# A change to a kernel

A Trainium2 kernel in raw Bass. Each change is traced through the code before it is run; then its result is given, and at the end why.

## The inputs

From the reference program:

~~~python
D_MODEL = 2048
BATCH = 1
SEQ = 256
DEPTH = 1
HEAD_DIM = 128
N_HEADS_A = 8
N_HEADS_B = 8
D_A = N_HEADS_A * HEAD_DIM
D_B = N_HEADS_B * HEAD_DIM
D_MIX = D_A + D_B
IDX_HEADS = 16
IDX_DIM = 64
DSA_TOPK_MAX = 256
MOBA_BLOCK = 256
MOBA_TOPK_MAX = 3
DSA_Q_CHUNK = 64
MOBA_Q_CHUNK = 16
RMS_EPS = 1e-6
NEG_INF = -1e30
COL_WIDTHS = [D_A, D_A, D_A, D_A,
              IDX_HEADS * IDX_DIM, IDX_DIM, IDX_HEADS,
              D_B, D_B, D_B, D_B]
D_IN = sum(COL_WIDTHS)
COL_SPLITS = [int(s) for s in np.cumsum(COL_WIDTHS)[:-1]]
D_MIX_2 = D_MODEL
RWKV_HEAD = 64
RWKV_WIDTH = D_MIX_2 // 2
RWKV_HEADS = RWKV_WIDTH // RWKV_HEAD
DECAY_LORA = 64
AAA_LORA = 64
GATE_LORA = 160
GN_EPS = 64e-5
QK_NOPE = 128
QK_ROPE = 64
V_HEAD = 128
MLA_WIDTH = D_MIX_2 - RWKV_WIDTH
MLA_HEADS = MLA_WIDTH // V_HEAD
Q_LORA = 512
KV_LORA = 512
ROPE_THETA = 10000.0
Q_BLOCK = 128
D_FF = 5632
CONV_W = 3
NORM_EPS = 1e-6
NEG_INF_2 = -1e30
D_IN_2 = sum(IN_SPLITS)
def setup_inputs(seed=0):
    out = dict(first_inputs(seed))
    for name, value in second_inputs(seed + 1).items():
        if name != "x":
            out[name + "_2"] = value
    return out
def setup_inputs(seed=0):
    import zlib
    import numpy as np
    out = dict(_drawn_inputs(seed))
    spreads = {}
    factors = {'b_ada': 5.589,
     'g_norm': 4.218,
     'q_norm_a': 8.0,
     'k_norm_a': 8.0,
     'k_norm_idx': 5.782,
     'q_norm_b': 8.0,
     'k_norm_b': 8.0,
     'rwkv_w2_2': 64.0,
     'rwkv_k_k_2': 27.481,
     'rwkv_gn_w_2': 16.184,
     'rwkv_gn_b_2': 45.61,
     'mla_q_norm_g_2': 8.0,
     'mla_kv_norm_g_2': 5.574,
     'ffn_conv_b_2': 27.61,
     'rwkv_k_a_2': 5.085,
     'rwkv_r_k_2': 3.729,
     'ffn_norm_g_2': 7.636}
    for name, (base, spread) in spreads.items():
        noise = np.random.default_rng([zlib.crc32(name.encode()), seed]).standard_normal(out[name].shape)
        drawn = base * np.exp(spread * noise) if base else spread * noise
        out[name] = jnp.asarray(drawn.astype(out[name].dtype))
    for name, factor in factors.items():
        out[name] = (out[name] * factor).astype(out[name].dtype)
    return out
~~~

## The kernel

This version passes the check below. Parts that the changes do not touch are left out, as marked.

~~~python
from contextlib import ExitStack
import numpy as np
import concourse.bass as bass
from concourse import mybir
F32 = mybir.dt.float32
F32R = mybir.dt.float32r
I32 = mybir.dt.int32
ALU = mybir.AluOpType
ACT = mybir.ActivationFunctionType
AX_X = mybir.AxisListType.X
ds = bass.ds
P = 128
L = 256
TT = L // P
D = 2048
KT = D // P
DH = 128
HEADS = 8
D_A = HEADS * DH
IDX_HEADS, IDX_DIM, TOPK = 16, 64, 64
IDX_COL = 4 * D_A
KW_COL = IDX_COL + IDX_HEADS * IDX_DIM
KW = IDX_DIM + IDX_HEADS
B_COL = KW_COL + KW
# ... lines 25 to 27 left out
NSLOT = 4
PK = 4
PIECES = KT // PK
CH = 512
RW = 1024
NP_ = 8
N = 64
C = 64
# ... lines 36 to 41 left out
ROPE = 64
# ... lines 43 to 66 left out
        self.eng, self.sem, self.n, self.i, self.per = eng, sem, 0, None, 0
# ... lines 68 to 75 left out
    def link(self, ins):
        self.mark(ins)
        self.wait()
# ... lines 79 to 85 left out
        self.sem, self.names, self.at = sem, names, 0
# ... lines 87 to 92 left out
def build(nc, a, out):
    ctx = ExitStack()
    with ctx:
        def sb(name, *shape, dt=F32):
            return ctx.enter_context(nc.sbuf_tensor(name, [P, *shape], dt))
        def sem(name):
            return ctx.enter_context(nc.semaphore(name))
        BANK = [ctx.enter_context(nc.psum_tensor(f"bank{i}", [P, 512], F32)) for i in range(8)]
# ... lines 101 to 104 left out
        X = sb("X", 0, TT, D)
        WR = sb("WR", 4096, NSLOT, PK * CH)
        WL = sb("WL", 4096, NSLOT, PK * CH, dt=F32R)
        WH = sb("WH", 12288, 2, PK * CH, dt=F32R)
        HX = sb("HX", 16384, 2, KT, L, dt=F32R)
        HH, HL = HX[:, 0], HX[:, 1]
        CW = sb("CW", 16384, KT, 32)
        YR = sb("YR", 20480, 8, L)
        cols = sb("cols", 24576, 4 * P)
        ident = sb("ident", 25088, P)
        level0T = sb("level0T", 25216, P)[:]
        small = sb("small", 25344, 512)
# ... lines 117 to 125 left out
        def at(off, *shape):
            n = int(np.prod(shape))
            assert off + n <= ARENA, (off, n)
            v = arena[:, off:off + n]
            used[0] = off + n
            if len(shape) == 1:
                return v
            names = "abcd"[:len(shape)]
            return v.rearrange(f"p ({' '.join(names)}) -> p {' '.join(names)}",
                               **{m: s for m, s in zip(names[1:], shape[1:])})
        def col(name, j=0, n=1):
            g, row, _ = VEC[name]
            return cols[:, g * P + row + j:g * P + row + j + n]
        mod = small[:, 0:48]
        cs = small[:, 48:64]
        gs = small[:, 64:80]
        qgain = small[:, 80:84]
        ss = small[:, 84:86]
# ... lines 144 to 149 left out
        hrstd = small[:, 216:232]
        top8 = small[:, 232:248].rearrange("p (t e) -> p t e", t=TT)
        cnt = small[:, 248:250]
        need = small[:, 250:252]
        kss = small[:, 252:254]
        krstd = small[:, 254:256]
        V1 = at(0, 2, TT, D_A)
# ... lines 157 to 163 stand in the diff
        QI = at(19968, 8, L)
        S_sb = at(16896, 2, SPAN)
        Pr = at(17664, 2, SPAN)
        PTs = at(18432, 2, SPAN)
        KI = at(22016, TT, KW)
        KIT = at(23200, L)
        KIX = at(22176, TT, 2, P)
        KB = at(22688, 2, L)
        relu = at(23200, 2, CH)
# ... lines 173 to 184 stand in the diff
        RKV = at(0, 24, L)
        HWA, HG0, HG1 = (at(6144 + 256 * i, L) for i in range(3))
# ... lines 187 to 189 left out
        CQ = at(9472, 4, LORA)
        YM = at(9472, TT, 1024)
        KPE = at(11520, TT, ROPE)
        CT = at(11648, 8, L)
        QN = at(13696, HEADS, L)
        KN = at(15744, HEADS, L)
# ... lines 196 to 227 left out
        Zi = [[at(22528 + 512 * par + 256 * s_, 4, N) for s_ in range(2)] for par in range(2)]
        Vp = [[at(15360 + 512 * par + 256 * s_, 4, N) for s_ in range(2)] for par in range(2)]
        Xi, T2, P1, Us = ([at(16384 + 512 * i + 256 * s_, 4, N) for s_ in range(2)] for i in range(4))
        LM = [[at(18432 + 1280 * s_ + 256 * i, 4, N) for i in range(5)] for s_ in range(2)]
        ST = [at(20992 + 256 * s_, 4, N) for s_ in range(2)]
        RK = WR[:, 2, :].rearrange("p (f n) -> p f n", f=8)
        level = [masks[:, N * i:N * (i + 1)] for i in range(6)]
        block_tmp = level0T
        low_block, fold_tmp = masks[:, 768:896].rearrange("p (two n) -> p two n", two=2), masks[:, 896:960]
        upto_diag, below = low_block[:, 0, :], low_block[:, 1, :]
# ... lines 238 to 241 left out
        end_s = small[:, 264:296].rearrange("p (f c) -> p f c", c=NCH)
        mid_s = small[:, 296:328].rearrange("p (f c) -> p f c", c=NCH)
# ... lines 244 to 260 left out
        piece_in = [sem(f"piece_in{s}") for s in range(NSLOT)]
        piece_done = sem("piece_done")
        lo_ready_dve = sem("lo_ready_dve")
        half_done = sem("half_done")
        act_took, dve_took = sem("act_took"), sem("dve_took")
        x_in, params_in = sem("x_in"), sem("params_in")
        rows_clear, consts_set = sem("rows_clear"), sem("consts_set")
# ... lines 268 to 273 stand in the diff
        xT_ready, xT_taken = sem("xT_ready"), sem("xT_taken")
        kiT_taken, ki_ready = sem("kiT_taken"), sem("ki_ready")
        ki_var, ki_rstd, kix_ready, kixT_ready, kb_ready = map(sem, ["ki_var", "ki_rstd", "kix_ready", "kixT_ready", "kb_ready"])
# ... lines 277 to 283 left out
        row_took, bgate_in, c_in, cT_ready, x_scaled = map(sem, ["row_took", "bgate_in", "c_in", "cT_ready", "x_scaled"])
        x_updated = sem("x_updated")
        stored = sem("stored")
        hi_ready, lo_ready, ht_ready, a_ready, c_wide = map(
            sem, ["hi_ready", "lo_ready", "ht_ready", "a_ready", "c_wide"])
# ... lines 289 to 343 left out
        def attention_act(act, heads, base, S_sb, Pr, PTs, beside=lambda h: None):
            def exps(h):
# ... lines 346 to 348 left out
                for t, (c0, w) in enumerate(((0, P), (P, L))):
                    act.activation(Pr[:, h % 2, c0:c0 + w], S_sb[:, h % 2, c0:c0 + w], ACT.Exp,
                                   bias=nmax[:, 2 * h + t:2 * h + t + 1],
                                   accum_out=rowsum[:, 2 * h + t:2 * h + t + 1]).then_inc(probs_ready, 1)
            def turn(h):
# ... lines 354 to 356 left out
                act.activation(PTs[:, h % 2, :], BANK[2 + h % 2][:, 0:SPAN], ACT.Copy).then_inc(probsT_taken, 1)
# ... lines 358 to 364 left out
        def attention_dve(dve, own, heads, base, bias, coef, emit, S_sb, beside=lambda h: None):
# ... lines 366 to 391 left out
        PARAM_DMAS = len(PARAMS) + 1 + 3 + 1
# ... lines 393 to 402 stand in the diff
        n_c = n_wag + PIECES
        n_rkv = n_c + 3 * PIECES
        n_low = n_rkv + 6 * PIECES
        n_uq = n_low + 2
        n_ukv = n_uq + 4
        n_g2 = n_ukv + 4
        n_wo2 = n_g2 + 2
# ... lines 410 to 422 stand in the diff
            if n_wag <= n < n_wag + PIECES:
# ... lines 424 to 430 stand in the diff
        WO2_ORDER = [(c, q) for qs in ((2, 3), (0, 1)) for c in (0, 1) for q in qs] + [
# ... lines 432 to 436 left out
        def lows_before(n):
            split = [m for m in range(n) if not whole(m)]
            both = sum(shared(m) for m in split)
            return 2 * len(split) - both, both
        def low_part(eng, n, s, more, ready):
            w = (s, width_of(n), tiles_of(n))
            eng.wait_ge(hi_ready, more * 2 + (2 * nth(n) + s + 1))
            eng.tensor_tensor(half(WL, n % NSLOT, *w), half(WR, n % NSLOT, *w), half(WH, nth(n) % 2, *w),
                              ALU.subtract).then_inc(ready, 1)
# ... lines 446 to 461 left out
        def view(tensor, at_slot, width, k=PK):
            return tensor[:, at_slot, :].rearrange("p (k n) -> p k n", k=k)[:, :, 0:width]
# ... lines 464 to 466 left out
        def _(sp):
            def load(n, src, width, k=PK, shift=0):
                if n >= NSLOT or not isinstance(shift, int):
                    sp.wait_ge(piece_done, shift + (n - NSLOT + 1))
                sp.dma_start(view(WR, n % NSLOT, width, k), src).then_inc(piece_in[n % NSLOT], 16)
            def chunk(n, w, c0, width, shift=0):
                for q in range(PIECES):
                    src = w[q * PK * P:(q + 1) * PK * P, ds(c0, width)]
                    load(n + q, src.rearrange("(k p) n -> p k n", p=P), width, shift=shift)
            w_ada, w_in, w_out = a["w_ada"][0], a["w_in"][0], a["w_out"][0]
            def ada_row(n, k, c0):
# ... lines 478 to 485 stand in the diff
                v = a[name]
# ... lines 487 to 489 left out
                if name == "rwkv_mu_2":
                    for r0, rn, c0, w in ((0, 26, 0, P), (26, 1, 26 * P, 32)):
                        sp.dma_start(rows[row + r0:row + r0 + rn, g, 0:w],
                                      v[c0:c0 + rn * w].rearrange("(a n) -> a n", a=rn)).then_inc(params_in, 16)
                else:
                    sp.dma_start(rows[row:row + r, g, :], v.rearrange("(a n) -> a n", n=P)).then_inc(params_in, 16)
            for tap in range(3):
                g, row, r = VEC[f"conv{tap}"]
# ... lines 498 to 512 stand in the diff
                chunk(n_wo, w_out, i * CH, CH, shift=i * PIECES)
            w_in2, w_uq, w_ukv = a["w_in_2"][0], a["mla_w_uq_2"][0], a["mla_w_ukv_2"][0]
            chunk(n_wag, w_in2, WAG_COL, 3 * P)
            for j in range(3):
                chunk(n_c + PIECES * j, w_in2, CQ_COL + sum(C_WIDTH[:j]), C_WIDTH[j])
            with sp.Fori(0, 6) as i:
                chunk(n_rkv, w_in2, i * CH, CH, shift=i * PIECES)
            def low_rank(n, name, p0, r0, r):
                sp.wait_ge(piece_done, n - NSLOT + 1)
                sp.dma_start(WR[p0:p0 + r, n % NSLOT, 0:RW], a[name][0, r0:r0 + r, :]).then_inc(piece_in[n % NSLOT], 16)
            low_rank(n_low, "rwkv_w2_2", 0, 0, 64)
            low_rank(n_low + 1, "rwkv_a2_2", 64, 0, 64)
            for n, w, width in ((n_uq, w_uq, 2 * (DH + ROPE)), (n_ukv, w_ukv, 4 * DH)):
                for j in range(4):
                    load(n + j, w[:, j * width:(j + 1) * width].rearrange("(k p) n -> p k n", p=P), width)
            low_rank(n_g2, "rwkv_g2_2", 0, 0, P)
            low_rank(n_g2 + 1, "rwkv_g2_2", 0, P, 32)
            for m, (c, q) in enumerate(WO2_ORDER):
                if m == 1:
                    sp.wait_ge(bonus_ready, 4)
                elif m == 2:
                    sp.wait_ge(y_sum, 1)
                src = a["w_out_2"][0][q * PK * P:(q + 1) * PK * P, c * CH:(c + 1) * CH]
                load(n_wo2 + m, src.rearrange("(k p) n -> p k n", p=P), CH)
            with sp.Fori(0, FF // CH) as i:
                for j, w in enumerate(("ffn_w_gate_2", "ffn_w_up_2")):
                    chunk(n_gu + PIECES * j, a[w][0], i * CH, CH, shift=i * (2 * PIECES))
            wd = a["ffn_w_down_2"][0]
            with sp.Fori(0, FT // PK) as i:
                for c in range(4):
                    src = wd[ds(i * (PK * P), PK * P), c * CH:(c + 1) * CH]
                    load(n_dn + c, src.rearrange("(k p) n -> p k n", p=P), CH, shift=i * PIECES)
            for s in range(2):
                for t in range(TT):
                    sp.wait_ge(fin_ready, TT * s + t + 1)
                    o = slice(s * D // 2, (s + 1) * D // 2)
                    sp.dma_start(out[0, t * P:(t + 1) * P, o], XN3[:, t, o]).then_inc(stored, 16)
            sp.wait_ge(stored, 16 * 2 * TT)
        @block.gpsimd
        def _(pool):
# ... lines 553 to 570 left out
            pool.memset(KIX[:, :, :, :], 0.0).then_inc(consts_set, 1)
            def low(n, more=0):
                for s in range(1 if shared(n) else 2):
                    low_part(pool, n, s, more, lo_ready)
            def lows(first, end):
# ... lines 576 to 583 stand in the diff
            lows(n_rkv, n_low)
            own.link(pool.memset(I2, 0.0))
# ... lines 586 to 596 left out
            pool.wait_ge(piece_done, n_low)
# ... lines 598 to 606 left out
            pool.memset(small[:, 507:508], 0.0).then_inc(k_mod, 1)
            pool.wait_ge(piece_done, n_g2)
            own.mark(pool.tensor_tensor(RK, R_, K_, ALU.mult))
            own.wait()
            pool.memset(small[:, 501:502], 0.0).then_inc(rk_raw, 1)
# ... lines 612 to 615 left out
            pool.wait_ge(piece_done, n_g2)
# ... lines 617 to 671 left out
        def _(pe):
            def split(n, k, more=0, pk=PK):
                by_pool, by_dve = lows_before(n)
                if k == pk // 2 and shared(n):
                    pe.wait_ge(lo_ready_dve, more + (by_dve + 1))
                elif k % (pk // 2) == 0:
                    pe.wait_ge(lo_ready, more * (1 if shared(n) else 2) + (by_pool + k // (pk // 2) + 1))
            def done(k, last, pk=PK):
                if k == pk // 2 - 1:
                    last.then_inc(half_done, 1)
                elif k == pk - 1:
                    last.then_inc(piece_done, 1)
            def arrived(n):
                pe.wait_ge(piece_in[n % NSLOT], 16 * (n // NSLOT + 1))
            def product(out, stat, mov, start, stop):
                pe.matmul(out, stat[0], mov[0], start=start, stop=False, skip_group_check=True)
                pe.matmul(out, stat[0], mov[1], start=False, stop=False, skip_group_check=True)
                return pe.matmul(out, stat[1], mov[0], start=False, stop=stop, skip_group_check=True)
            def tok_chunk(n, pair, width, more=0, begin=lambda kk: None, rot=0):
                for q in range(PIECES):
                    wh, wl = view(WH, nth(n + q) % 2, width), view(WL, (n + q) % NSLOT, width)
                    for k in range(PK):
                        kk = q * PK + k
# ... lines 695 to 701 left out
            def feat_chunk(n, pair, width, more=0, begin=lambda kk: None, pk=PK):
                for q in range(KT // pk):
                    wh, wl = view(WH, nth(n + q) % 2, width, pk), view(WL, (n + q) % NSLOT, width, pk)
                    for k in range(pk):
                        kk = q * pk + k
                        begin(kk)
                        split(n + q, k, more, pk)
                        for f in range(width // P):
                            o = slice(f * P, (f + 1) * P)
                            last = product(BANK[2 * pair + f // 2][:, (f % 2) * L:(f % 2 + 1) * L],
                                           (wh[:, k, o], wl[:, k, o]), (HH[:, kk, :], HL[:, kk, :]),
                                           kk == 0 and f % 2 == 0, kk == KT - 1)
                        done(k, last, pk)
            def wide_chunk(n, first, width, more=0, begin=lambda kk: None):
                for q in range(PIECES):
                    wh, wl = view(WH, nth(n + q) % 2, width), view(WL, (n + q) % NSLOT, width)
                    for k in range(PK):
                        kk = q * PK + k
# ... lines 720 to 728 left out
                        done(k, last)
            def ada_piece(n, k, bank):
                arrived(n)
                for g in range(4):
                    o = slice(32 * g, 32 * g + 32)
# ... lines 734 to 745 stand in the diff
                    pe.wait_ge(xT_taken, 2 * (base + g - 1))
                for f in range(2):
                    for t in range(TT):
                        o = bank[:, f * L + t * P:f * L + (t + 1) * P]
                        x = src[:, t, (2 * g + f) * P:(2 * g + f + 1) * P]
# ... lines 751 to 756 left out
            def taken(ht, *turn):
                def begin(kk):
                    if kk % 2 == 0:
                        if turn and kk // 2 + 2 < 8:
                            turn[0](kk // 2 + 2)
                        pe.wait_ge(ht_ready, ht + kk // 2 + 1)
                return begin
            pe.wait_ge(consts_set, 1)
# ... lines 765 to 772 stand in the diff
            last.then_inc(colsT_ready, 1)
# ... lines 774 to 797 stand in the diff
                w = (t + 1) * P
# ... lines 799 to 802 left out
                pe.matmul(BANK[4 + t][:, 0:2 * w].rearrange("p (a n) -> p a n", a=2), QI[:, j, t * P:(t + 1) * P], KB[:, :, 0:w],
                          start=True, stop=True).then_inc(idx_ready, 1)
            def index_from(s):
                def begin(kk):
                    if kk % 2 == 1:
                        index_step(s + kk // 2)
# ... lines 809 to 814 stand in the diff
                    tok_chunk(n_br + PIECES * j, (j + 1) % 2, CH, more=b * (8 * PIECES),
                              **(dict(begin=index_from(8 * (j - 5))) if b == 0 and j in (5, 6) else {}))
# ... lines 817 to 826 left out
            pe.wait_ge(c_wide, 2)
            pe.wait_ge(act_took, ACT_RKV)
# ... lines 829 to 838 left out
            def gate_chunk(g):
                o = slice(32 * g, 32 * g + 1)
                if g >= 2:
                    pe.wait_ge(gate_took, g - 1)
# ... lines 843 to 849 stand in the diff
                if c >= 2:
                    pe.wait_ge(x_updated, 2 * (c - 1))
                tok_chunk(n_wo + PIECES * c, c % 2, CH, **(dict(begin=taken(8, turn_y)) if c == 0 else {}))
# ... lines 853 to 860 left out
            for j in range(3):
                if j == 1:
                    pe.wait_ge(xT_taken, 2 * 24)
                elif j == 2:
                    pe.wait_ge(act_took, ACT_RKV + 2)
                tok_chunk(n_c + PIECES * j, 2 + (1 + j) % 2, C_WIDTH[j])
            def rkv_chunk(i, j):
# ... lines 868 to 871 left out
                else:
                    pe.wait_ge(act_took, ACT_RKV + 6)
# ... lines 874 to 881 left out
            pe.wait_ge(act_took, ACT_RKV + 6)
# ... lines 883 to 1130 left out
            def down(g, first, final, more=0):
                pe.wait_ge(a_ready, more + (g + 1))
                for c in range(4):
# ... lines 1134 to 1136 left out
                    wh, wl = view(WH, nth(n) % 2, CH), view(WL, n % NSLOT, CH)
# ... lines 1138 to 1151 left out
        def _(act):
            own = Chain(act, act_chain_s)
            act.dma_start(c_rows[0:KT, :], a["c"][0].rearrange("(a n) -> a n", n=P)).then_inc(c_in, 16)
            for t in range(TT):
                act.dma_start(X[:, t, :], a["x"][0, t * P:(t + 1) * P, :]).then_inc(x_in, 16)
            def high(n, more=0, first=lambda s: None):
                for s in range(2):
                    first(s)
                    if s == 0:
                        act.wait_ge(piece_in[n % NSLOT], more * (16 // NSLOT) + 16 * (n // NSLOT + 1))
                    if nth(n) >= 2 or not isinstance(more, int):
                        if s == 0:
                            act.wait_ge(half_done, more + (nth(n) - 1))
                        else:
                            act.wait_ge(piece_done, more + (SPLIT[nth(n) - 2] + 1))
                    w = (s, width_of(n), tiles_of(n))
                    act.activation(half(WH, nth(n) % 2, *w), half(WR, n % NSLOT, *w), ACT.Copy).then_inc(hi_ready, 1)
            def rest_then_next(n, more=0, following=True, rest=True):
                for q in (2, 3, 4, 5)[0 if rest else 2:4 if following else 2]:
                    high(n + q, more)
            def sqrt_of(dst, src):
                return act.activation(dst, src, ACT.Sqrt)
            def read_chunk(n, pair, dsts, func=ACT.Copy, more=0, width=CH, parts=P):
                act.wait_ge(piece_done, more + (n + PIECES))
                for t, dst in enumerate(dsts):
                    act.activation(dst, BANK[2 * pair + t][0:parts, 0:width], func).then_inc(act_took, 1)
            act.wait_ge(cT_ready, 1)
# ... lines 1179 to 1196 stand in the diff
                    for f in range(2):
                        k = 2 * g + f
                        act.activation(dsts[k], BANK[4 + (base + g) % 2][:, f * L:(f + 1) * L], ACT.Copy,
                                       scale=gains[k] if gains else 1.0).then_inc(xT_taken, 1)
            def take_split(hf, groups, base, ht, n, gains=None, biases=None):
                for g in range(groups):
# ... lines 1203 to 1205 left out
                    if g >= 2:
                        act.wait_ge(ht_ready, ht + g - 1)
                    for f in range(2):
                        k = 2 * g + f
                        src = BANK[4 + (base + g) % 2][:, f * L:(f + 1) * L]
                        if biases:
                            ins = act.activation(hf[:, g % 2, f, :], src, ACT.Identity, bias=biases[k], scale=gains[k])
                        else:
# ... lines 1214 to 1241 stand in the diff
                act.wait_ge(idx_ready, s + 1)
                if s >= 2:
                    act.wait_ge(relu_used, s - 1)
                act.activation(relu[:, t, 0:w], BANK[4 + t][:, 0:w], ACT.Relu).then_inc(relu_ready, 1)
            for b in range(2):
                more = b * (8 * PIECES)
                for j in range(8):
# ... lines 1249 to 1261 stand in the diff
                        if j >= 2:
                            act.wait_ge(headT_ready, b * 4 + (j - 1))
                        read_chunk(n, pair, [stage[:, j % 2, t, :] for t in range(TT)], more=more)
                    elif j < 6:
                        read_chunk(n, pair, [V1[:, ds(b, 1), t, (j - 4) * CH:(j - 3) * CH].rearrange("p o n -> p (o n)")
# ... lines 1267 to 1270 left out
                    if 1 <= j <= 4:
                        c = j - 1
                        act.wait_ge(headT_ready, b * 4 + c + 1)
                        dst = QT if c < 2 else KTT
                        for g in range(2):
                            h = 4 * (c % 2) + 2 * g
                            act.activation(dst[:, ds(b, 1), h:h + 2, :].rearrange("p o a n -> p (o a n)"),
                                           BANK[4 + 2 * (c % 2) + g][:, :], ACT.Copy,
                                           scale=qgain[:, ds(b + (0 if c < 2 else 2), 1)]).then_inc(headT_taken, 1)
            act.wait_ge(piece_done, n_gate)
            act.dma_start(gate_row, a["b_ada"][0:1, 2 * D:3 * D].to_broadcast([P, D])).then_inc(bgate_in, 16)
            def gate_then_high(h):
                if h == 2 * HEADS - 1:
                    act.wait_ge(piece_done, n_gate + KT)
                    act.activation(gate_sum, BANK[0][:, :], ACT.Copy).then_inc(row_took, 1)
# ... lines 1286 to 1289 left out
            def squares(c, junk, base):
                for t in range(TT):
                    act.wait_ge(x_updated, base + 2 * c + t + 1)
                    act.activation(junk[:, t, c * CH:(c + 1) * CH], X[:, t, c * CH:(c + 1) * CH], ACT.Square,
                                   accum_out=sq4[:, 4 * t + c:4 * t + c + 1]).then_inc(ssq_ready, 1)
            def norm_act(q):
                act.wait_ge(var_ready, q + 1)
                sqrt_of(rstd, rstd).then_inc(rstd_ready, 1)
# ... lines 1298 to 1434 left out
            for g in range(4):
                act.wait_ge(y_normed, g + 1)
                for k in (2 * g, 2 * g + 1):
                    act.activation(YR[:, k, :], YR[:, k, :], ACT.Identity, bias=col("rwkv_gn_b_2", k),
                                   scale=col("rwkv_gn_w_2", k)).then_inc(y_scaled, 1)
# ... lines 1440 to 1447 left out
            act.dma_start(fg_row, a["final_norm_g_2"].rearrange("(o n) -> o n", o=1).to_broadcast([P, D])).then_inc(fg_in, 16)
# ... lines 1449 to 1466 left out
        def _(dve):
# ... lines 1468 to 1471 left out
            def norm_dve(q):
                if q:
                    dve.wait_ge(ssq_ready, 2 + 8 * q)
                    own.link(dve.tensor_reduce(ss, sq4.rearrange("p (t c) -> p t c", t=TT), AX_X, ALU.add))
                else:
                    dve.wait_ge(ssq_ready, 2)
                inverse_mean(rstd, ss, D).then_inc(var_ready, 1)
            def make_diag(q):
                dve.wait_ge(rstd_ready, q + 1)
                for t in range(TT):
                    dve.tensor_scalar(diag[:, t, :], ident[:], rstd[:, t:t + 1], None, ALU.mult).then_inc(xn_ready, 1)
            def ht_split(hf, groups, base, first):
                for g in range(groups):
                    k = slice(first + 2 * g, first + 2 * g + 2)
# ... lines 1486 to 1496 stand in the diff
            for g, r in enumerate(GROUP_ROWS):
                last = dve.tensor_copy(cols[:, g * P:g * P + r], BANK[6][:, g * P:g * P + r])
            last.then_inc(cols_ready, 1)
            dve.wait_ge(cols_ready, 1)
# ... lines 1501 to 1521 stand in the diff
                own.link(dve.tensor_reduce(kss[:, t:t + 1], square[:, t, 0:IDX_DIM], AX_X, ALU.add))
            inverse_mean(krstd, kss, IDX_DIM).then_inc(ki_var, 1)
            dve.wait_ge(ki_rstd, 1)
            dve.wait_ge(consts_set, CONSTS)
            for t in range(TT):
                for lo in range(2):
# ... lines 1528 to 1573 left out
            for b in range(2):
                for j in range(4):
# ... lines 1576 to 1578 left out
                    dve.wait_ge(act_took, b * 16 + 6 + 2 * (j + 1))
# ... lines 1580 to 1586 left out
                        last = dve.tensor_scalar(v, v, hr[:, g:g + 1], None, ALU.mult)
                    last.then_inc(head_normed, 1)
# ... lines 1589 to 1595 stand in the diff
                return dve.scalar_tensor_tensor(out=z, in0=o, scalar=inv, in1=z, op0=ALU.mult, op1=ALU.mult)
            attention_dve(dve, own, 2 * HEADS, 0,
# ... lines 1598 to 1607 left out
            for c in range(4):
# ... lines 1609 to 1611 left out
                dve.wait_ge(piece_done, n_wo + PIECES * (c + 1))
# ... lines 1613 to 1683 left out
            with dve.Fori(0, 3) as i:
                own.enter(i, 4)
                for j in range(2):
# ... lines 1687 to 1691 left out
                    for f in range(4):
                        last = dve.scalar_tensor_tensor(out=RKV[:, ds(8 * i + (4 * j + f), 1), :].rearrange("p o n -> p (o n)"),
# ... lines 1694 to 1840 left out
            def gate_up(i):
# ... lines 1842 to 1855 left out
                for f in range(4):
                    w = lambda t: cols[:, ds(4 * i + (tap[t] + f), 1)]
                    last = dve.scalar_tensor_tensor(out=CV[:, f, :], in0=RAWF[:, f, 0:L], scalar=w(0), in1=CV[:, f, :],
# ... lines 1859 to 1921 left out
~~~

## The check

Each version is built for the chip and then run in the instruction-level simulator with its race detector on. The run must end, and the outputs must be finite and agree with the reference within bounds. A version can fail by a data race, a semaphore race, a deadlock, NaN or inf, wrong values, a read of memory that it has not written, or a refusal by the build. The simulator fills memory that was never written with NaN and refuses most reads of bytes that still belong to an earlier tile.

## Change 1, to the kernel above

~~~diff
--- before.py
+++ after.py
@@ -157,7 +157,7 @@
         Z1 = at(4096, 2, TT, D_A)
         QT = at(8192, 2, HEADS, L)
         KTT = at(12288, 2, HEADS, L)
-        XN = at(8192, TT, D)
+        XN = [at(o, D) for o in (5120, 19968)]
         rows = at(16384, 4, P)
         stage = at(16896, 2, TT, CH)
         square = at(18944, TT, CH)
@@ -173,12 +173,15 @@
         score = at(24224, SPAN)
         work = at(24608, SPAN)
         kin_g = at(24992, IDX_DIM)
-        mod_row = at(4096, 2, CH)
+        mod_row = at(4096, CH)
+        CA = at(4608, KT, 32)
+        ada_w = [at(8192 + PK * CH * i, PK * CH) for i in range(4)]
         gate_sum = at(19200, CH)
         xT = at(0, KT, L)
         c_rows = at(16896, P)
         gate_row = at(19968, D)
         group_col = ident[:].rearrange("p (g m) -> p g m", m=32)[:, :, 0]
+        half_col = small[:, 400:402]
         ones = level0T
         wo_tmp = at(10752, 2, CH)
         hf1 = at(16896, 2, 2, L)
@@ -268,6 +271,8 @@
         pool_chain, dve_chain_s, act_chain_s = sem("pool_chain"), sem("dve_chain"), sem("act_chain")
         colsT_ready, cols_ready = sem("colsT_ready"), sem("cols_ready")
         cs_ready = sem("cs_ready")
+        ada_in = [sem(f"ada_in{s}") for s in range(4)]
+        ada_done = sem("ada_done")
         mod_ready, mod_cols_ready = sem("mod_ready"), sem("mod_cols_ready")
         gate_ready, gate_took = sem("gate_ready"), sem("gate_took")
         ssq_ready, var_ready, rstd_ready, xn_ready = sem("ssq_ready"), sem("var_ready"), sem("rstd_ready"), sem("xn_ready")
@@ -393,10 +398,8 @@
         block = ctx.enter_context(nc.Block())
         RAW_C = 4 * 6 + 3
         ACT_RKV = 38
-        n_ada = 0
-        n_kw = n_ada + 2 * KT
-        n_qi = n_kw + 1
-        n_br = n_qi + 2 * PIECES
+        n_in = 0
+        n_br = n_in + 3 * PIECES
         n_gate = n_br + 16 * PIECES
         n_wo = n_gate + KT
         n_wag = n_wo + 4 * PIECES
@@ -410,13 +413,13 @@
         n_gu = n_wo2 + 4 * PIECES
         n_dn = n_gu + 2 * (FF // CH) * PIECES
         def whole(n):
-            return n < n_kw or n_gate <= n < n_wo or n_low <= n < n_wo2
+            return n_gate <= n < n_wo or n_low <= n < n_wo2
         C_WIDTH = (384, 384, 320)
         C_PARTS = [[((0, 384), 0, (0, 384))],
                    [((0, 128), 0, (384, 512)), ((128, 384), 1, (0, 256))],
                    [((0, 256), 1, (256, 512)), ((256, 320), 2, (0, 64))]]
         def width_of(n):
-            if n == n_kw:
+            if n_in <= n < n_in + 4 * PIECES and n % 4 == 0:
                 return P
             if n_c <= n < n_rkv:
                 return C_WIDTH[(n - n_c) // PIECES]
@@ -424,7 +427,7 @@
                 return 3 * P
             return CH
         def tiles_of(n):
-            return KT if n == n_kw else PK
+            return PK
         def nth(n):
             return n - sum(whole(m) for m in range(n))
         n_end = n_dn + 4 * (FT // PK)
@@ -478,8 +481,20 @@
                 if n >= NSLOT:
                     sp.wait_ge(piece_done, n - NSLOT + 1)
                 sp.dma_start(WR[:, n % NSLOT, :], w_ada[k * P:(k + 1) * P, c0:c0 + D]).then_inc(piece_in[n % NSLOT], 16)
-            for k in range(NSLOT):
-                ada_row(n_ada + k, k, D)
+            w_mod = w_ada[:, 0:2 * D].rearrange("(i k p) (h c n) -> i c p k h n", k=2, p=P, h=2, c=4)
+            def ada_quarter(m, first, end):
+                for i in range(first, end):
+                    n = 8 * m + i
+                    if n >= 4:
+                        sp.wait_ge(ada_done, n - 3)
+                    for k in range(2):
+                        sp.dma_start(ada_w[n % 4][:, k * 2 * CH:(k + 1) * 2 * CH].rearrange("p (h n) -> p h n", h=2),
+                                     w_mod[i, m, :, k]).then_inc(ada_in[n % 4], 16)
+            def in_piece(q, i):
+                c0, width = ((KW_COL, P), (IDX_COL, CH), (IDX_COL + CH, CH), (0, CH))[i]
+                src = w_in[q * PK * P:(q + 1) * PK * P, c0:c0 + width]
+                load(n_in + 4 * q + i, src.rearrange("(k p) n -> p k n", p=P), width)
+            ada_quarter(0, 0, 4)
             sp.wait_ge(rows_clear, 1)
             for name, _ in PARAMS:
                 g, row, r = VEC[name]
@@ -498,15 +513,22 @@
                 sp.dma_start(rows[row:row + r, g, :],
                               a["ffn_conv_w_2"][0, tap, :].rearrange("(a n) -> a n", n=P)).then_inc(params_in, 16)
             sp.dma_start(kin_g, a["k_norm_idx"][0:1, :].to_broadcast([P, IDX_DIM])).then_inc(params_in, 16)
-            for k in range(NSLOT, KT):
-                ada_row(n_ada + k, k, D)
-            for k in range(KT):
-                ada_row(n_ada + KT + k, k, 0)
-            load(n_kw, w_in[:, KW_COL:KW_COL + P].rearrange("(k p) n -> p k n", p=P), P, KT)
-            for j in range(2):
-                chunk(n_qi + PIECES * j, w_in, IDX_COL + j * CH, CH)
-            with sp.Fori(0, 2) as b, sp.Fori(0, 8) as j:
-                chunk(n_br, w_in, b * B_COL + j * CH, CH, shift=b * (8 * PIECES) + j * PIECES)
+            ada_quarter(0, 4, 8)
+            for q in range(4):
+                in_piece(q, 0)
+                in_piece(q, 1)
+                if q < 3:
+                    ada_quarter(q + 1, 0, 3)
+                in_piece(q, 2)
+                if q < 3:
+                    ada_quarter(q + 1, 3, 5)
+                in_piece(q, 3)
+                if q < 3:
+                    ada_quarter(q + 1, 5, 8)
+            with sp.Fori(1, 8) as j:
+                chunk(n_br, w_in, j * CH, CH, shift=j * PIECES)
+            with sp.Fori(0, 8) as j:
+                chunk(n_br + 8 * PIECES, w_in, B_COL + j * CH, CH, shift=j * PIECES)
             for k in range(KT):
                 ada_row(n_gate + k, k, 2 * D)
             with sp.Fori(0, 4) as i:
@@ -576,8 +598,8 @@
                 with pool.Fori(0, (end - first) // PIECES) as i:
                     for q in range(PIECES):
                         low(first + q, i * PIECES)
-            low(n_kw)
-            lows(n_qi, n_gate)
+            lows(n_in, n_in + 4 * PIECES)
+            lows(n_br + PIECES, n_gate)
             lows(n_wo, n_wag)
             for n in range(n_wag, n_rkv):
                 low(n)
@@ -734,12 +756,41 @@
                     last = pe.matmul(bank[o, :], CW[:, k, :], WR[:, n % NSLOT, g * CH:(g + 1) * CH], start=k == 0,
                                      stop=k == KT - 1)
                 last.then_inc(piece_done, 1)
+            def mod_piece(n):
+                i = n % 8
+                pe.wait_ge(ada_in[n % 4], 32 * (n // 4 + 1))
+                if i == 0 and n >= 8:
+                    pe.wait_ge(mod_ready, n // 8)
+                for g in range(4):
+                    o = slice(32 * g, 32 * g + 32)
+                    last = pe.matmul(BANK[0][o, :], CA[:, 2 * i + g // 2, :], ada_w[n % 4][:, g * CH:(g + 1) * CH],
+                                     start=i == 0, stop=i == 7)
+                last.then_inc(ada_done, 1)
             def mod_cols(m):
                 pe.wait_ge(row_took, m + 1)
                 for j in range(4):
-                    last = pe.matmul(BANK[2 + m][:, 4 * j:4 * j + 4], mod_row[:, m, j * P:(j + 1) * P], group_col,
+                    last = pe.matmul(BANK[0][:, 2 * j:2 * j + 2], mod_row[:, j * P:(j + 1) * P], half_col,
                                      start=True, stop=True)
                 last.then_inc(mod_cols_ready, 1)
+            def piece(n, q, token, first, width):
+                wh, wl = view(WH, nth(n) % 2, width), view(WL, n % NSLOT, width)
+                for k in range(PK):
+                    kk = q * PK + k
+                    if kk % 2 == 0:
+                        pe.wait_ge(ht_ready, kk // 2 + 1)
+                    split(n, k)
+                    if token:
+                        for t in range(TT):
+                            o = slice(t * P, (t + 1) * P)
+                            last = product(BANK[first + t][:, 0:width], (HH[:, kk, o], HL[:, kk, o]),
+                                           (wh[:, k, :], wl[:, k, :]), kk == 0, kk == KT - 1)
+                    else:
+                        for f in range(width // P):
+                            o = slice(f * P, (f + 1) * P)
+                            last = product(BANK[first + f // 2][:, (f % 2) * L:(f % 2 + 1) * L],
+                                           (wh[:, k, o], wl[:, k, o]), (HH[:, kk, :], HL[:, kk, :]),
+                                           kk == 0 and f % 2 == 0, kk == KT - 1)
+                    done(k, last)
             def to_feature(src, g, first, base, scaled=False):
                 bank = BANK[first + (base + g) % 2]
                 if base + g >= 2:
@@ -765,8 +816,8 @@
             pe.wait_ge(c_in, 16)
             pe.transpose(BANK[7][:, 0:KT], c_rows[0:KT, :], ident[0:KT, 0:KT]).then_inc(cT_ready, 1)
             pe.wait_ge(c_wide, 1)
-            for k in range(KT // 2):
-                ada_piece(n_ada + k, k, BANK[0])
+            for n in range(4):
+                mod_piece(n)
             pe.wait_ge(params_in, PARAM_DMAS * 16)
             for g, r in enumerate(GROUP_ROWS):
                 last = pe.transpose(BANK[6][:, g * P:g * P + r], rows[0:r, g, :], ident[0:r, 0:r])
@@ -774,24 +825,26 @@
             pe.wait_ge(xn_ready, 2)
             for g in range(8):
                 to_feature(X, g, 4, 0, scaled=True)
-            for k in range(KT // 2, KT):
-                ada_piece(n_ada + k, k, BANK[0])
-            for k in range(KT):
-                ada_piece(n_ada + KT + k, k, BANK[1])
-                if k == 3:
-                    mod_cols(0)
-            mod_cols(1)
-            feat_chunk(n_kw, 0, P, begin=taken(0), pk=KT)
-            feat_chunk(n_qi, 1, CH)
-            pe.wait_ge(kiT_taken, 1)
-            for t in range(TT):
-                last = pe.transpose(BANK[6][:, t * P:t * P + P], KIT[:, t * P:(t + 1) * P], ident[:])
-            last.then_inc(ki_ready, 1)
-            feat_chunk(n_qi + PIECES, 0, CH)
+            for n in range(4, 8):
+                mod_piece(n)
+            for q in range(4):
+                more = 8 * (q + 1)
+                mod_cols(q)
+                for i, (token, first, width) in enumerate(((False, 1, P), (False, 4, CH), (False, 6, CH), (True, 2, CH))):
+                    if q < 3:
+                        for n in range(*((0, 3), (3, 5), (5, 7), (7, 8))[i]):
+                            mod_piece(more + n)
+                    piece(n_in + 4 * q + i, q, token, first, width)
+                    if q == 3 and i == 1:
+                        pe.wait_ge(kiT_taken, 1)
+                        for t in range(TT):
+                            last = pe.transpose(BANK[0][:, t * P:t * P + P], KIT[:, t * P:(t + 1) * P], ident[:])
+                        last.then_inc(ki_ready, 1)
+            pe.wait_ge(act_took, 4)
             pe.wait_ge(kix_ready, 4)
             for lo in range(2):
                 for t in range(TT):
-                    last = pe.transpose(BANK[6][:, lo * L + t * P:lo * L + (t + 1) * P], KIX[:, t, lo, :], ident[:])
+                    last = pe.transpose(BANK[4][:, lo * L + t * P:lo * L + (t + 1) * P], KIX[:, t, lo, :], ident[:])
             last.then_inc(kixT_ready, 1)
             def index_step(s):
                 j, t = s // 2, s % 2
@@ -809,6 +862,8 @@
                 return begin
             for b in range(2):
                 for j in range(8):
+                    if b == 0 and j == 0:
+                        continue
                     if b == 0 and j == 1:
                         pe.wait_ge(kb_ready, 1)
                     pe.wait_ge(act_took, b * 16 + 6 + 2 * j - 2)
@@ -843,7 +898,7 @@
                 pe.matmul(BANK[6 + g % 2][:, :], ones[o, :], gate_sum[o, :], start=True, stop=True).then_inc(gate_ready, 1)
             turn_y(0)
             turn_y(1)
-            pe.wait_ge(row_took, 3)
+            pe.wait_ge(row_took, 5)
             gate_chunk(0)
             gate_chunk(1)
             for c in range(4):
@@ -1179,18 +1234,13 @@
             act.activation(cs, BANK[7][:, 0:KT], ACT.Silu).then_inc(cs_ready, 1)
             act.wait_ge(x_in, 32)
             for t in range(TT):
-                act.activation(XN[:, t, :], X[:, t, :], ACT.Square, accum_out=ss[:, t:t + 1]).then_inc(ssq_ready, 1)
+                act.activation(XN[t], X[:, t, :], ACT.Square, accum_out=ss[:, t:t + 1]).then_inc(ssq_ready, 1)
             act.wait_ge(var_ready, 1)
             sqrt_of(rstd, rstd).then_inc(rstd_ready, 1)
             for g in range(8):
                 act.wait_ge(xT_ready, g + 1)
                 act.activation(xT[:, 2 * g:2 * g + 2, :].rearrange("p f n -> p (f n)"), BANK[4 + g % 2][:, :],
                                ACT.Copy).then_inc(xT_taken, 2)
-            for m in range(2):
-                act.wait_ge(piece_done, n_ada + KT * (m + 1))
-                act.activation(mod_row[:, m, :], BANK[m][:, :], ACT.Copy).then_inc(row_took, 1)
-            high(n_kw)
-            high(n_qi)
             def take_feature(dsts, base, gains=None):
                 for g in range(len(dsts) // 2):
                     act.wait_ge(xT_ready, base + g + 1)
@@ -1214,28 +1264,36 @@
                             ins = act.activation(hf[:, g % 2, f, :], src, ACT.Copy, scale=gains[k] if gains else 1.0)
                         ins.then_inc(xT_taken, 1)
                 high(n + 3)
-            act.wait_ge(mod_ready, 1)
-            for k in range(KT):
-                act.activation(xT[:, k, :], xT[:, k, :], ACT.Identity, bias=mod[:, k:k + 1],
-                               scale=gs[:, k:k + 1]).then_inc(x_scaled, 1)
-            high(n_qi + 1)
-            act.wait_ge(piece_done, n_kw + 1)
-            act.activation(KIT, BANK[0][:, 0:L], ACT.Copy).then_inc(kiT_taken, 1)
-            rest_then_next(n_qi)
+            for q in range(4):
+                act.wait_ge(ada_done, 8 * (q + 1))
+                act.activation(mod_row, BANK[0][:, :], ACT.Copy).then_inc(row_took, 1)
+                high(n_in + 4 * q)
+                act.wait_ge(mod_ready, q + 1)
+                for k in range(4 * q, 4 * q + 4):
+                    act.activation(xT[:, k, :], xT[:, k, :], ACT.Identity, bias=mod[:, k:k + 1],
+                                   scale=gs[:, k:k + 1]).then_inc(x_scaled, 1)
+                high(n_in + 4 * q + 1)
+                if q == 3:
+                    act.wait_ge(piece_done, n_in + 13)
+                    act.activation(KIT, BANK[1][:, 0:L], ACT.Copy).then_inc(kiT_taken, 1)
+                high(n_in + 4 * q + 2)
+                high(n_in + 4 * q + 3)
             act.wait_ge(ki_ready, 1)
             for t in range(TT):
-                act.activation(KI[:, t, :], BANK[6][:, t * P:t * P + KW], ACT.Copy).then_inc(act_took, 1)
-            for j in range(2):
-                if j == 1:
-                    high(n_qi + PIECES + 2)
-                    act.wait_ge(ki_var, 1)
-                    sqrt_of(krstd, krstd).then_inc(ki_rstd, 1)
-                    for q in (3, 4, 5):
-                        high(n_qi + PIECES + q)
-                read_chunk(n_qi + PIECES * j, (1 + j) % 2, [QI[:, 4 * j + 2 * t:4 * j + 2 * t + 2, :].rearrange(
-                    "p a n -> p (a n)") for t in range(TT)])
+                act.activation(KI[:, t, :], BANK[0][:, t * P:t * P + KW], ACT.Copy).then_inc(act_took, 1)
+            def take_queries(j):
+                act.wait_ge(piece_done, n_in + 14 + j)
+                for t in range(TT):
+                    act.activation(QI[:, 4 * j + 2 * t:4 * j + 2 * t + 2, :].rearrange("p a n -> p (a n)"),
+                                   BANK[4 + 2 * j + t][:, :], ACT.Copy).then_inc(act_took, 1)
+            take_queries(0)
+            high(n_br + PIECES)
+            act.wait_ge(ki_var, 1)
+            sqrt_of(krstd, krstd).then_inc(ki_rstd, 1)
+            take_queries(1)
+            high(n_br + PIECES + 1)
             act.wait_ge(kixT_ready, 1)
-            act.activation(KB.rearrange("p a n -> p (a n)"), BANK[6][:, :], ACT.Copy).then_inc(kb_ready, 1)
+            act.activation(KB.rearrange("p a n -> p (a n)"), BANK[4][:, :], ACT.Copy).then_inc(kb_ready, 1)
             def index_relu(s):
                 t = s % 2
                 w = (t + 1) * 2 * P
@@ -1249,13 +1307,14 @@
                     n, pair = n_br + PIECES * j, (j + 1) % 2
                     scoring = b == 0 and j in (5, 6)
                     relus = lambda p: dict(first=lambda s: index_relu(8 * (j - 5) + 2 * p + s)) if scoring else {}
-                    high(n + 2, more, **relus(0))
-                    high(n + 3, more, **relus(1))
+                    if b or j:
+                        high(n + 2, more, **relus(0))
+                        high(n + 3, more, **relus(1))
                     if 1 <= j <= 4:
                         act.wait_ge(head_var, b * 4 + j)
                         hr = hrstd[:, 8 * ((j - 1) % 2):8 * ((j - 1) % 2) + 8]
                         sqrt_of(hr, hr).then_inc(head_rstd, 1)
-                    if b == 0 or j < 7:
+                    if (b == 0 or j < 7) and b + j:
                         high(n + 4, more, **relus(2))
                         high(n + 5, more, **relus(3))
                     if j < 4:
@@ -1486,11 +1545,12 @@
                     dve.wait_ge(xT_taken, 2 * (base + g + 1))
                     own.link(dve.tensor_copy(HH[:, k, :], hf[:, g % 2]))
                     dve.tensor_tensor(HL[:, k, :], hf[:, g % 2], HH[:, k, :], ALU.subtract).then_inc(ht_ready, 1)
-            def spread_c():
-                dve.tensor_copy(CW[:, :, :], cs.unsqueeze(2).to_broadcast([P, KT, 32])).then_inc(c_wide, 1)
+            def spread_c(dst):
+                dve.tensor_copy(dst, cs.unsqueeze(2).to_broadcast([P, KT, 32])).then_inc(c_wide, 1)
             dve.wait_ge(consts_set, 1)
             dve.wait_ge(cs_ready, 1)
-            spread_c()
+            spread_c(CA)
+            own.link(dve.tensor_tensor(half_col, group_col[:, 0:2], group_col[:, 2:4], ALU.add))
             norm_dve(0)
             make_diag(0)
             dve.wait_ge(colsT_ready, 1)
@@ -1501,21 +1561,20 @@
             for b in range(2):
                 own.mark(dve.tensor_scalar(qgain[:, b:b + 1], col(("q_norm_a", "q_norm_b")[b]), float(DH) ** -0.5, None, ALU.mult))
                 own.mark(dve.tensor_copy(qgain[:, 2 + b:3 + b], col(("k_norm_a", "k_norm_b")[b])))
-            def add_bias(m, at_col):
-                by_block = lambda v: v.rearrange("p (g j) -> p j g", g=4)
-                dve.wait_ge(mod_cols_ready, m + 1)
-                return dve.tensor_tensor(by_block(mod[:, at_col:at_col + KT]),
-                                         BANK[2 + m][:, 0:KT].rearrange("p (j g) -> p j g", g=4),
-                                         by_block(col("b_ada", at_col, KT)), ALU.add)
-            own.link(add_bias(0, KT))
-            own.link(dve.tensor_scalar(gs, mod[:, KT:2 * KT], 1.0, None, ALU.add))
-            own.link(dve.tensor_tensor(gs, gs, col("g_norm", 0, KT), ALU.mult))
-            add_bias(1, 0).then_inc(mod_ready, 1)
-            for g in range(8):
-                k = slice(2 * g, 2 * g + 2)
-                dve.wait_ge(x_scaled, 2 * (g + 1))
-                own.link(dve.tensor_copy(HH[:, k, :], xT[:, k, :]))
-                dve.tensor_tensor(HL[:, k, :], xT[:, k, :], HH[:, k, :], ALU.subtract).then_inc(ht_ready, 1)
+            two_rows = lambda v: v.rearrange("p (h k) -> p h k", h=2)
+            for q in range(4):
+                o = slice(4 * q, 4 * q + 4)
+                dve.wait_ge(mod_cols_ready, q + 1)
+                own.link(dve.tensor_tensor(two_rows(mod[:, 0:2 * KT])[:, :, o],
+                                           BANK[0][:, 0:8].rearrange("p (j h) -> p h j", h=2),
+                                           two_rows(col("b_ada", 0, 2 * KT))[:, :, o], ALU.add))
+                dve.scalar_tensor_tensor(out=gs[:, o], in0=mod[:, KT + 4 * q:KT + 4 * q + 4], scalar=1.0,
+                                         in1=col("g_norm", 4 * q, 4), op0=ALU.add, op1=ALU.mult).then_inc(mod_ready, 1)
+                for g in (2 * q, 2 * q + 1):
+                    k = slice(2 * g, 2 * g + 2)
+                    dve.wait_ge(x_scaled, 2 * (g + 1))
+                    own.link(dve.tensor_copy(HH[:, k, :], xT[:, k, :]))
+                    dve.tensor_tensor(HL[:, k, :], xT[:, k, :], HH[:, k, :], ALU.subtract).then_inc(ht_ready, 1)
             dve.wait_ge(act_took, 2)
             for t in range(TT):
                 own.link(dve.tensor_tensor(square[:, t, 0:IDX_DIM], KI[:, t, 0:IDX_DIM], KI[:, t, 0:IDX_DIM], ALU.mult))
@@ -1589,7 +1648,7 @@
                 if b == 0:
                     choose_keys()
             dve.wait_ge(piece_done, n_gate)
-            spread_c()
+            spread_c(CW[:, :, :])
             def emit(h, t, o, inv):
                 b, hh = h // HEADS, h % HEADS
                 z = Z1[:, b, t, hh * DH:(hh + 1) * DH]
~~~

### Trace

1. The diff, hunk by hunk.
- Arena: XN becomes two tiles, at 5120 and 19968. mod_row shrinks to 4096..4608. New CA at 4608..5120 and ada_w in four slots over 8192..16384. half_col is small 400:402.
- Semaphores: ada_in[0..3] and ada_done are added.
- Numbering: n_ada, n_kw and n_qi go. n_in = 0 and n_br = 12. whole, width_of and tiles_of follow.
- SP: modulation weights go to ada_w, and input pieces 0..15 are interleaved over q. The branch loop splits into (1,8) and (0,8).
- Pool: lows(0,16), then lows(16, n_gate).
- PE: mod_piece, mod_cols into BANK[0], piece over banks 1 to 7, KI transposes in BANK[0], KIX transposes in BANK[4]. Branch chunk b=0, j=0 is skipped. row_took wait 3 becomes 5.
- ACT: a q loop, take_queries, KB from BANK[4], fewer high calls at b=0, j=0.
- DVE: spread_c(dst), half_col, a q loop for mod, gs and HH/HL.

2. Arena. ada_w covers 8192..16384 and rows starts at 16384. CA ends at 5120, where XN[0] starts; XN[0] ends at 7168. XN[1] covers 19968..22016 and KI starts at 22016. xT ends at 4096. QI reuses XN[1] later, written by ACT itself. QT and KTT reuse ada_w only after the ada_done 32 chain. No overlap is live.

3. Modulation algebra. In `w_mod[i, m, :, k]`, slot columns are k*1024 + h*512, so g = 2k+h. `CA[:, 2 * i + g // 2, :]` matches row tile 2i+k. Quadrants 0 and 2 hold h=0; 1 and 3 hold h=1. half_col adds group columns 0+2 and 1+3. The output is (j h), and DVE reads it as `p h j` into mod column 16h+4q+j. gs takes mod[16+4q..] plus 1, times g_norm. The values are right.

4. BANK[0] turnover. mod_piece 7 increments ada_done to 8, ACT copies, row_took=1, mod_cols(0) writes, DVE reads, mod_ready=1. mod_piece 8 has `pe.wait_ge(mod_ready, n // 8)`, that is 1. Middle trip, n=16: mod_ready 2. ACT rewrites mod_row for q=1 only after mod_ready 1, so mod_cols(0) has finished reading. mod_ready rides on the gs instruction, after the linked mod write.

5. Can SP, PE and ACT block each other? SP n=12 waits ada_done 9, which is mod_piece 8, before piece 0 on PE and needing only mod_ready 1. n=15 waits ada_done 12, mod_piece 11, after piece 0, whose load was issued. In q=1, n=16 waits 13 and n=20 waits 17: mod_piece 16 needs mod_ready 2, row_took 2 and ada_done 16. ACT reaches the q=1 copy after high(3), which needs half_done 2 and piece_done 2. Piece 4's load precedes these SP waits. n=23 waits 20, mod_piece 19, after piece 4. The last trip has no modulation loads. No cycle.

6. PSUM banks of the pieces: 1; 4,5; 6,7; 2,3. Feature output f=1 has start=False after f=0 cleared the bank, so it overwrites, as the Trainium skill's PSUM page states for clear bits. Earlier readers of banks 4 to 7 are behind ht_ready 1: x_scaled comes after ACT's xT copies, and DVE copied cols earlier. Closed.

7. KI and queries. KIT waits piece_done 13, which is piece 12. take_queries(0) waits 14 (piece 13) and take_queries(1) waits 15 (piece 14). KIX transposes write BANK[4] after act_took 4, meaning KI twice and banks 4 and 5 read. act_took totals 6 before the branch loop, as DVE's `b * 16 + 6 + 2 * (j + 1)` needs.

8. ACT lookahead: pieces 16 and 17 are split before the loop, and j=0 adds none. j=1 starts at n+2 = 18. The count continues unbroken. Branch load j=1 gives wait 16+q-3, the right value. row_took 4+1 = 5.

9. The renumbering also moves every later piece to another WR slot. Are slots fixed by name anywhere? Yes: `RK = WR[:, 2, :].rearrange(...)`, untouched by the diff.
 Before: n_br = 32+1+8 = 41. From n_br to n_g2: 64+16+16+4+12+24+2+4+4 = 146. n_g2 was 187, slot 3. Slot 2's last piece was 186.
 After: n_g2 = 12+146 = 158, and 158 % 4 = 2. Piece 158, the first part of rwkv_g2_2, lands in slot 2.

10. Who orders RK against it? Pool runs `pool.wait_ge(piece_done, n_g2)` and then `pool.tensor_tensor(RK, R_, K_, ALU.mult)`. Before, piece_done 187 meant pieces up to 186 were finished, so slot 2 was free. SP's next slot 2 load was 190, m = 1 of WO2_ORDER, guarded by `if m == 1: sp.wait_ge(bonus_ready, 4)`. After, piece_done 158 means pieces up to 157 are finished, and 157 is in slot 1.

11. SP issues piece 158 in low_rank after `piece_done, n - NSLOT + 1` = 155, as `WR[0:128, 2, 0:1024]`. That wait does not include RK. Pool's wait for 158 includes neither the DMA's arrival nor PE's use of piece 158, since that use is what would raise `piece_done` past 158. RK's 8 × 256 words fill the whole slot, so both writes hit the same bytes. The Trainium skill's DMA page says data is known landed only at the full completion count; Pool's printed path waits on no piece_in[2].

12. Could the bonus guard help? It is at m = 1, now piece 161, slot 1, after piece 158 has been issued. The y_sum guard at m = 2 now precedes the next slot 2 load, 162. Neither stands before 158. Pool's omitted lines 612 to 615 come after the RK write and cannot order it after the load of piece 158. Other late scratch in WR, if any, lies in omitted lines.

13. Ranking. The early rewrite holds together in values, counts and progress. The slot shift makes RK and g2 piece 158 share WR slot 2 with no order between Pool's write and the DMA write. It is present on every schedule; corrupted gate weights or bonus products would be the finite effect, but a race detector meets the unordered access first. The forecast is a data race in WR slot 2.

Verdict before the run: it fails with a data race (chance of passing: 4 in 100).

### Result

The version failed with a data race.

~~~text
RaceCondition: Single-core race (core 0)
WRITE(WR_50) without proper synchronization with prior op WRITE(WR_50) that updates piece_in2 to 640, but this WRITE only waited on piece_in2 >= 624. The prior op is SDMA packets on HWDGE queue of SP (qSPDynamicHW) engines 0,1,2,3,4,5,6,7,8,9,10,11,12,13,14,15 (#247 on engine 0).
Prior Instruction I-469 :  SP DMACopy wait:S[piece_done]>=155 out=[dt.float32@WR_50_set+4096:[[8192, 128], [1, 1024]]] in=[dt.float32@in_rwkv_g2_2_set:[[1024, 128], [1, 1024]]] queue=qSPDynamicHW mode=Copy oob_is_err=True cce_op=AluOpType.bypass single_packet=False ant_dge_precooked=True  update:S[piece_in2]+=16
Current Instruction I-932 :  PL TensorTensor wait:S[piece_done]>=158 out=[dt.float32@WR_50_set+4096:[[8192, 128], [1, 2048]]] in=[dt.float32@arena_62_set:[[25600, 128], [1, 2048]], dt.float32@arena_62_set+2048:[[25600, 128], [1, 2048]]] op=AluOpType.mult  update:S[pool_chain]++1
~~~

## Trying a fix

Steps 9 to 11 found this fault: I-469 is SP's load of piece 158 into WR slot 2, after `piece_done` 155, and I-932 is Pool's `RK` product after 158. `piece_in2` 640 is that load's completion; Pool's waits reach only 624. `RK` must follow the 29-piece shift, from slot 2 to slot 1.

~~~diff
--- before.py
+++ after.py
@@ -234,5 +234,5 @@
         LM = [[at(18432 + 1280 * s_ + 256 * i, 4, N) for i in range(5)] for s_ in range(2)]
         ST = [at(20992 + 256 * s_, 4, N) for s_ in range(2)]
-        RK = WR[:, 2, :].rearrange("p (f n) -> p f n", f=8)
+        RK = WR[:, 1, :].rearrange("p (f n) -> p f n", f=8)
         level = [masks[:, N * i:N * (i + 1)] for i in range(6)]
         block_tmp = level0T
~~~

Slot 1 holds piece 157, which `piece_done` 158 covers before Pool writes `RK`. Its next load is 161, m = 1, behind `bonus_ready` 4, so both sides close with the printed waits. Space is unchanged. The risk is left-out scratch likely tied to another WR slot, perhaps what the `y_sum` wait at m = 2 guards, or to a WH half whose parity moved. The run has not yet shown anything beyond this point, so a hidden second fault is possible, but a pass is likelier. Chance of passing: 69 in 100.

The patched version passed the check.

The run confirms that `RK` in slot 1 passes the check; the patched version was not run on a chip. The patch cures the fault and keeps the whole change, with no new wait. The printed waits close only the side before `RK`'s first write; that `bonus_ready` 4 comes after `RK`'s last reader rests on left-out lines, and the pass supports it in the simulator. The index is again a literal that another renumbering would break. The `y_sum` wait at m = 2 now precedes slot 2's load, and whether it could stand at m = 3 rests on left-out lines. The forecast's scratch behind it was a guess.

## Why change 1 failed

A buffer that borrows a ring slot needs two orders: its first write after the slot's last piece is finished, and the slot's next load after its last reader. Before the change slot 2 had both, from `piece_done` 187 and from `bonus_ready` at m = 1. The renumbering passed both to slot 1, while the fixed index stayed behind.

The rule comes from the code and the message. A chip could be harmed too, depending on timing: a shared slot cannot hold both the gate weights and `RK`, and no printed wait separates their uses (not run).

The trace in hindsight. Steps 9 to 11 decided it, and they hold for the DMA write against Pool's write. The result bears out step 12's point that neither later guard protects piece 158. PE's weight read against Pool's write is not named by the message, and PE's use of the piece lies in left-out lines. The patched version is free of the clash, since `RK` leaves slot 2. Step 12 rightly left other late scratch in `WR` open. The pass supports steps 2 to 8 in the simulator only.

To carry over. When a change renumbers pieces of a ring of slots, recompute each later piece's number modulo the slot count, and check every buffer that borrows a slot by a fixed index against its last user, its next load and the guard on that load.
